# Rescheduling of startup loads, the SGU gate's v normalisation, and the query and key steps of the attention head groups in a hand-synchronised trunk kernel

A Trainium2 kernel in raw Bass, reviewed for correctness before it was run.

## The reference

~~~python
import math
import jax
import jax.numpy as jnp
from jax import lax
import numpy as np
D_MODEL = 1024
BATCH = 1
SEQ = 512
DEPTH = 2
DEC_BATCH = 1
DEC_SEQ = 64
PAST_LEN = 1024
CHUNK = 64
N_MIXERS = 2
N_A = (DEPTH + 1) // 2
N_B = DEPTH // 2
SGU_CHUNK = 128
D_SGU = 2 * D_MODEL
SGU_GROUP_DIM = 128
SGU_GROUPS = D_SGU // SGU_GROUP_DIM
N_HEADS = 16
Q_LORA = 384
KV_LORA = 256
NOPE_DIM = 64
ROPE_DIM = 32
V_DIM = 64
QK_DIM = NOPE_DIM + ROPE_DIM
ATTN_SCALE = 1.0 / math.sqrt(QK_DIM)
ROPE_BASE = 10000.0
Q_BLOCK = 128
D_FF = 4 * D_MODEL
EPS = 1e-6
NEG_INF = -1e30
kernel_name = 'streaming_sgu_mla_hybrid_step'
def rms_norm(x, g):
    xf = x.astype(jnp.float32)
    y = xf * lax.rsqrt(jnp.mean(xf * xf, axis=-1, keepdims=True) + EPS)
    return (y * g.astype(jnp.float32)).astype(x.dtype)
def rope(x, pos):
    half = ROPE_DIM // 2
    inv = ROPE_BASE ** (-jnp.arange(half, dtype=jnp.float32) / half)
    ang = pos.astype(jnp.float32)[:, None] * inv[None, :]
    ang = ang.reshape((ang.shape[0],) + (1,) * (x.ndim - 3) + (half,))
    cos, sin = jnp.cos(ang), jnp.sin(ang)
    xf = x.astype(jnp.float32)
    x1, x2 = xf[..., :half], xf[..., half:]
    return jnp.concatenate([x1 * cos - x2 * sin, x1 * sin + x2 * cos], axis=-1).astype(x.dtype)
def chunk_causal_mask(n):
    c = jnp.arange(n) // CHUNK
    return c[:, None] >= c[None, :]
def sgu_mixer(h, w_in, norm_g, w_s, b_s, w_out, rows):
    B, S, _ = h.shape
    z = jax.nn.gelu(h @ w_in, approximate=False)
    u, v = jnp.split(z, 2, axis=-1)
    v = rms_norm(v, norm_g)
    ws = w_s[:, :rows, :rows] * chunk_causal_mask(rows).astype(w_s.dtype)[None]
    vg = v.reshape(B, S // rows, rows, SGU_GROUPS, SGU_GROUP_DIM)
    mixed = jnp.einsum('gij,bcjgd->bcigd', ws, vg) + b_s[:, :rows].T[None, None, :, :, None]
    y = u * mixed.reshape(B, S, D_SGU)
    return y @ w_out, v
def mla_project(h, pos, w_in, q_norm_g, kv_norm_g, w_uq, q_nope_g, q_rope_g, k_rope_g):
    B, S, _ = h.shape
    a = h @ w_in
    c_q, c_kv, k_r = jnp.split(a, [Q_LORA, Q_LORA + KV_LORA], axis=-1)
    c_q = rms_norm(c_q, q_norm_g)
    c_kv = rms_norm(c_kv, kv_norm_g)
    k_r = rope(rms_norm(k_r, k_rope_g), pos)
    q = (c_q @ w_uq).reshape(B, S, N_HEADS, QK_DIM)
    q_nope = rms_norm(q[..., :NOPE_DIM], q_nope_g)
    q_rope = rope(rms_norm(q[..., NOPE_DIM:], q_rope_g), pos)
    return q_nope, q_rope, c_kv, k_r
def mla_expand(c_kv, w_ukv, k_nope_g):
    B, S, _ = c_kv.shape
    kv = (c_kv @ w_ukv).reshape(B, S, N_HEADS, NOPE_DIM + V_DIM)
    k_nope = rms_norm(kv[..., :NOPE_DIM], k_nope_g)
    return k_nope, kv[..., NOPE_DIM:]
def mla_attend(q_nope, q_rope, k_nope, k_rope, v, mask):
    s = (jnp.einsum('bqhd,bkhd->bhqk', q_nope, k_nope, preferred_element_type=jnp.float32)
         + jnp.einsum('bqhr,bkr->bhqk', q_rope, k_rope, preferred_element_type=jnp.float32)) * ATTN_SCALE
    if mask is not None:
        s = jnp.where(mask, s, NEG_INF)
    p = jax.nn.softmax(s, axis=-1).astype(v.dtype)
    return jnp.einsum('bhqk,bkhd->bqhd', p, v)
def mla_prompt_attention(q_nope, q_rope, k_nope, k_rope, v):
    B, S = q_nope.shape[:2]
    nq = S // Q_BLOCK
    qn_b = q_nope.reshape(B, nq, Q_BLOCK, N_HEADS, NOPE_DIM).transpose(1, 0, 2, 3, 4)
    qr_b = q_rope.reshape(B, nq, Q_BLOCK, N_HEADS, ROPE_DIM).transpose(1, 0, 2, 3, 4)
    k_chunk = jnp.arange(S) // CHUNK
    def one_block(args):
        bi, qn, qr = args
        q_chunk = (bi * Q_BLOCK + jnp.arange(Q_BLOCK)) // CHUNK
        mask = k_chunk[None, :] <= q_chunk[:, None]
        return mla_attend(qn, qr, k_nope, k_rope, v, mask[None, None])
    o = lax.map(one_block, (jnp.arange(nq), qn_b, qr_b))
    return o.transpose(1, 0, 2, 3, 4).reshape(B, S, N_HEADS * V_DIM)
def sqrelu_mlp(h, w_up, w_down):
    return jnp.square(jax.nn.relu(h @ w_up)) @ w_down
def setup_inputs(seed: int = 0) -> dict:
    key = jax.random.key(seed)
    ks = jax.random.split(key, 24)
    def nrm(k, shape, scale):
        return jax.random.normal(k, shape, jnp.float32) * scale
    def gain(k, shape):
        return 1.0 + 0.1 * jax.random.normal(k, shape, jnp.float32)
    return {
        'x_prompt': nrm(ks[0], (BATCH, SEQ, D_MODEL), 1.0),
        'x_sample': nrm(ks[1], (DEC_BATCH, DEC_SEQ, D_MODEL), 1.0),
        'cache_kv_latent': nrm(ks[2], (N_B, DEC_BATCH, PAST_LEN, KV_LORA), 1.0),
        'cache_k_rope': nrm(ks[3], (N_B, DEC_BATCH, PAST_LEN, ROPE_DIM), 1.0),
        'mix_norm_g': gain(ks[4], (DEPTH, D_MODEL)),
        'mlp_norm_g': gain(ks[5], (DEPTH, D_MODEL)),
        'sgu_w_in': nrm(ks[6], (N_A, D_MODEL, 2 * D_SGU), D_MODEL ** -0.5),
        'sgu_norm_g': gain(ks[7], (N_A, D_SGU)),
        'sgu_w_s': nrm(ks[8], (N_A, SGU_GROUPS, SGU_CHUNK, SGU_CHUNK), 0.5 * SGU_CHUNK ** -0.5),
        'sgu_b_s': gain(ks[9], (N_A, SGU_GROUPS, SGU_CHUNK)),
        'sgu_w_out': nrm(ks[10], (N_A, D_SGU, D_MODEL), D_SGU ** -0.5),
        'mla_w_in': nrm(ks[11], (N_B, D_MODEL, Q_LORA + KV_LORA + ROPE_DIM), D_MODEL ** -0.5),
        'mla_q_norm_g': gain(ks[12], (N_B, Q_LORA)),
        'mla_kv_norm_g': gain(ks[13], (N_B, KV_LORA)),
        'mla_w_uq': nrm(ks[14], (N_B, Q_LORA, N_HEADS * QK_DIM), Q_LORA ** -0.5),
        'mla_w_ukv': nrm(ks[15], (N_B, KV_LORA, N_HEADS * (NOPE_DIM + V_DIM)), KV_LORA ** -0.5),
        'mla_q_nope_g': gain(ks[16], (N_B, NOPE_DIM)),
        'mla_q_rope_g': gain(ks[17], (N_B, ROPE_DIM)),
        'mla_k_nope_g': gain(ks[18], (N_B, NOPE_DIM)),
        'mla_k_rope_g': gain(ks[19], (N_B, ROPE_DIM)),
        'mla_w_o': nrm(ks[20], (N_B, N_HEADS * V_DIM, D_MODEL), (N_HEADS * V_DIM) ** -0.5),
        'mlp_w_up': nrm(ks[21], (DEPTH, D_MODEL, D_FF), D_MODEL ** -0.5),
        'mlp_w_down': nrm(ks[22], (DEPTH, D_FF, D_MODEL), D_FF ** -0.5),
    }
def reference(x_prompt, x_sample, cache_kv_latent, cache_k_rope, mix_norm_g, mlp_norm_g,
              sgu_w_in, sgu_norm_g, sgu_w_s, sgu_b_s, sgu_w_out,
              mla_w_in, mla_q_norm_g, mla_kv_norm_g, mla_w_uq, mla_w_ukv,
              mla_q_nope_g, mla_q_rope_g, mla_k_nope_g, mla_k_rope_g, mla_w_o,
              mlp_w_up, mlp_w_down):
    n_prompt = x_prompt.shape[1]
    n_new = x_sample.shape[1]
    pos_prompt = jnp.arange(n_prompt)
    pos_sample = PAST_LEN + jnp.arange(n_new)
    xp, xs = x_prompt, x_sample
    lat_p, kr_p, lat_s, kr_s, sgu_v_s = [], [], [], [], []
    for i in range(DEPTH):
        j = i // N_MIXERS
        hp = rms_norm(xp, mix_norm_g[i])
        hs = rms_norm(xs, mix_norm_g[i])
        if i % N_MIXERS == 0:
            sgu_w = (sgu_w_in[j], sgu_norm_g[j], sgu_w_s[j], sgu_b_s[j], sgu_w_out[j])
            mp, _ = sgu_mixer(hp, *sgu_w, SGU_CHUNK)
            ms, v_new = sgu_mixer(hs, *sgu_w, n_new)
            sgu_v_s.append(v_new)
        else:
            proj = (mla_w_in[j], mla_q_norm_g[j], mla_kv_norm_g[j], mla_w_uq[j],
                    mla_q_nope_g[j], mla_q_rope_g[j], mla_k_rope_g[j])
            qn, qr, c, kr = mla_project(hp, pos_prompt, *proj)
            kn, v = mla_expand(c, mla_w_ukv[j], mla_k_nope_g[j])
            mp = mla_prompt_attention(qn, qr, kn, kr, v) @ mla_w_o[j]
            lat_p.append(c)
            kr_p.append(kr)
            qn, qr, c, kr = mla_project(hs, pos_sample, *proj)
            c_all = jnp.concatenate([cache_kv_latent[j], c], axis=1)
            kr_all = jnp.concatenate([cache_k_rope[j], kr], axis=1)
            kn, v = mla_expand(c_all, mla_w_ukv[j], mla_k_nope_g[j])
            o = mla_attend(qn, qr, kn, kr_all, v, None)
            ms = o.reshape(o.shape[0], n_new, N_HEADS * V_DIM) @ mla_w_o[j]
            lat_s.append(c)
            kr_s.append(kr)
        xp = xp + mp
        xs = xs + ms
        xp = xp + sqrelu_mlp(rms_norm(xp, mlp_norm_g[i]), mlp_w_up[i], mlp_w_down[i])
        xs = xs + sqrelu_mlp(rms_norm(xs, mlp_norm_g[i]), mlp_w_up[i], mlp_w_down[i])
    new_kv_latent_prompt = jnp.stack(lat_p)
    new_k_rope_prompt = jnp.stack(kr_p)
    new_kv_latent_sample = jnp.stack(lat_s)
    new_k_rope_sample = jnp.stack(kr_s)
    new_sgu_v_sample = jnp.stack(sgu_v_s)
    return (xp, xs, new_kv_latent_prompt, new_k_rope_prompt, new_kv_latent_sample, new_k_rope_sample, new_sgu_v_sample)
_drawn_inputs = setup_inputs
def setup_inputs(seed=0):
    import zlib
    import numpy as np
    out = dict(_drawn_inputs(seed))
    spreads = {}
    factors = {'cache_k_rope': 3.539,
     'mla_q_norm_g': 8.0,
     'mla_q_nope_g': 8.0,
     'mla_q_rope_g': 8.0,
     'mla_k_nope_g': 8.0}
    for name, (base, spread) in spreads.items():
        noise = np.random.default_rng([zlib.crc32(name.encode()), seed]).standard_normal(out[name].shape)
        drawn = base * np.exp(spread * noise) if base else spread * noise
        out[name] = jnp.asarray(drawn.astype(out[name].dtype))
    for name, factor in factors.items():
        out[name] = (out[name] * factor).astype(out[name].dtype)
    return out
~~~

## The kernel before

This version passed the check below.

Parts that the change does not touch are left out, as marked.

~~~python
from contextlib import ExitStack
import numpy as np
import concourse.bass as bass
from concourse import mybir
F32 = mybir.dt.float32
F32R = mybir.dt.float32r
ALU = mybir.AluOpType
ACT = mybir.ActivationFunctionType
AX_X = mybir.AxisListType.X
P = 128
D = 1024
KD = D // P
SEQ, DEC, PAST = 512, 64, 1024
T = SEQ + DEC
TH = T // 2
NT = 5
ROWS = [P] * 4 + [DEC]
CHUNK = 64
DS = 2 * D
GROUPS = DS // P
DFF = 4 * D
HEADS, NOPE, ROPE, VD = 16, 64, 32, 64
QK = NOPE + ROPE
QL, KL = 384, 256
KEYS = SEQ + PAST + DEC
KT_N = 13
SKEYS = PAST + DEC
EPS = 1e-6
MASKED = -1e30
SCALE = 1.0 / float(QK) ** 0.5
HG = 4
NG = HEADS // HG
UNIT = 1024
SLOTS = 4
SCRATCH = 26112
U_V = 0
U_SGU = 16
U_MLP0 = 48
U_IN = 112
U_GRP = 120
U_O = 136
U_MLP1 = 144
UNITS = 208
F_SGU, F_MLP0, F_O, F_MLP1 = 0, 32, 96, 104
B_SGU, B_MLP0, B_O, B_MLP1 = 0, 16, 48, 56
PROMPT = [("prompt", h, b) for h in range(HG) for b in range(4)]
ITEMS = PROMPT[:3] + [("sample", 0, 0), ("sample", 1, 0)] + PROMPT[3:]
NI = len(ITEMS)
SAMPLE_ITEM = 3
PIECES = []
# ... lines 51 to 55 left out
NP = len(PIECES)
EVEN_PIECES = (NP + 1) // 2
RING = 3
SCORE_BANK, PIECE_BANK, OUT_BANK = 0, 3, 6
OUTS = [("prompt", 0), ("sample", 0), ("prompt", 1), ("prompt", 2), ("sample", 1), ("prompt", 3)]
NO = len(OUTS)
# ... lines 62 to 84 left out
ORDER = attention_order()
ACT_ORDER = []
# ... lines 87 to 107 left out
SCORE_PLAN = score_banks()
def build_trunk(nc, xt, gains, stream, ws, bs, sgu_gcol, sgu_grow, cache_ct, cache_krt, lat_g, q_nope_g,
                q_rope_g, k_nope_g, rope_cs, mask_rows, out_x, out_kv, out_kr, out_v):
    with ExitStack() as ctx:
        sem_of = lambda name: ctx.enter_context(nc.semaphore(name))
# ... lines 113 to 133 left out
        LAT = QL + KL + ROPE
# ... lines 135 to 203 left out
        ps = ctx.enter_context(nc.psum_tensor("ps", [P, 8, 512], F32))
# ... lines 205 to 289 left out
        TILE_BANKS = (2, 0)
        STAT = 7
        SETUPS = 6
        CONSTS = 6
        def halves(a):
            return a.rearrange("p (n c) -> p n c", n=2)
        def tile_psum(slot):
            b = TILE_BANKS[slot]
            return ps[:, b:b + 2, 0:TH]
# ... lines 299 to 328 left out
            item, tiles = PIECES[p]
            w = len(tiles) * P
            eng.wait_ge(piece_turned, g * NP + (p + 1))
            if p >= RING:
                eng.wait_ge(pv_done, g * NP + (p - RING + 1))
            copy(turned[:, p % RING, 0:w], ps[:, PIECE_BANK + p % RING, 0:w]).then_inc(piece_set, 1)
        def piece_set(p):
            return piece_odd if p % 2 else piece_even
        def pieces_by(p):
            return NP - EVEN_PIECES if p % 2 else EVEN_PIECES
        block = ctx.enter_context(nc.Block())
        @block.sync
        def _(sp):
            for u in range(SLOTS):
                sp.dma_start(raw[:, u, :], stream[u]).then_inc(raw_loaded[u], 16)
            with sp.Fori(1, UNITS // SLOTS, 1) as i:
                for u in range(SLOTS):
                    sp.wait_ge(split_lo, (i - 1) * SLOTS + u + 1)
                    sp.dma_start(raw[:, u, :], stream[i * SLOTS + u]).then_inc(raw_loaded[u], 16)
        @block.gpsimd
        def _(pool):
            loads, units = pool.alloc_register("loads"), pool.alloc_register("units")
            nc.gpsimd.memset(ident[:], 0.0).then_inc(ident_zero, 1)
            nc.gpsimd.memset(ones[:], 1.0).then_inc(ones_set, 1)
            nc.gpsimd.memset(var_tok[:], 1.0).then_inc(set_up, 1)
            nc.gpsimd.memset(ss_v[:], 1.0).then_inc(set_up, 1)
            nc.gpsimd.memset(ss_lat[:], 1.0).then_inc(set_up, 1)
            nc.gpsimd.memset(ss_q[:], 1.0).then_inc(set_up, 1)
            nc.gpsimd.memset(ss_k[:], 1.0).then_inc(set_up, 1)
            pool.wait_ge(ident_zero, 1)
            nc.gpsimd.affine_select(out=ident[:], in_=ident[:], compare_op=ALU.not_equal, fill=1.0, base=0,
                                    pattern=[[-1, P]], channel_multiplier=1).then_inc(ident_set, 1)
            def split(u, n, i, first=False):
# ... lines 362 to 366 left out
                pool.wait_ge(raw_loaded[u], 16 if first else loads)
                nc.gpsimd.tensor_scalar(w_hi[:, u, :], raw[:, u, :], 1.0, 0.0, ALU.mult, ALU.add).then_inc(split_hi, 1)
                pool.wait_ge(split_hi, n + 1)
                nc.gpsimd.tensor_tensor(w_lo[:, u, :], raw[:, u, :], w_hi[:, u, :].bitcast(F32),
# ... lines 371 to 388 left out
            with pool.Fori(0, NG, 1) as g:
# ... lines 390 to 400 left out
                for tiles, rows in ((slice(0, 4), P), (slice(4, 5), DEC)):
                    nc.gpsimd.tensor_tensor(q_tok[0:rows, tiles, :, NOPE:QK], rope_a[0:rows, tiles],
                                            rope_b[0:rows, tiles], ALU.add).then_inc(q_ready, 1)
                for u in range(SLOTS):
                    split(u, g * SLOTS + (U_GRP + SLOTS + u), g + (U_GRP + SLOTS) // SLOTS)
# ... lines 406 to 409 left out
        def _(pe):
# ... lines 411 to 431 left out
            H = (h_hi, h_lo)
            HID = (hid_hi, hid_lo)
# ... lines 434 to 476 left out
            with pe.Fori(0, 2, 1) as half:
# ... lines 478 to 480 left out
                with pe.Fori(0, 2, 1) as i:
                    for u in range(4):
# ... lines 483 to 486 left out
                        pe.wait_ge(tok_read, 10 + 20)
                        pe.wait_ge(vn_ready, g * 2 + 2)
                        pe.wait_ge(mix_read, g * 2 + 2)
                        b = 4 + 2 * (u % 2)
# ... lines 491 to 553 left out
            def head_group(g, first):
# ... lines 555 to 586 left out
                for j in range(KT_N):
                    r = key_rows(j)
                    keys = slice(key_at(j), key_at(j) + r)
                    if j >= 4:
                        pe.wait_ge(k_ready, g * KT_N + (j - 3))
                    elif j == 3:
                        pe.wait_ge(q_read, g * NT + NT)
                    elif j and not first:
                        pe.wait_ge(hid_ready, g * 2 + B_O)
                    for k in range(2):
                        w = slice(k * 512, (k + 1) * 512)
                        last = three(ps[0:r, key_bank(j), :], cT_hi[:, k, keys], cT_lo[:, k, keys],
                                     w_hi[:, 3, w], w_lo[:, 3, w], k == 0, k == 1)
                    last.then_inc(kv_done if j < KT_N - 1 else unit_done, 1)
                    if j >= 3:
                        turn_keys(j - 3)
# ... lines 603 to 626 left out
                def score(i):
                    _, a, blk = ITEMS[i]
                    (bank,), (before,) = SCORE_PLAN[("score", i)]
                    if before is None:
                        pe.wait_ge(qT_set, g * NT + NT)
                        if bank == SCORE_BANK + 2:
                            pe.wait_ge(k_ready, g * KT_N + (KT_N - 1))
                    elif before[0] == "gather":
                        pe.wait_ge(hid_ready, g * 2 + (B_O + 1))
                    else:
                        pe.wait_ge(probs_set, g * NI + (before[1] + 1))
# ... lines 638 to 643 left out
                def score_samples():
                    pe.wait_ge(kT_set, g * KT_N + KT_N)
                    for pair in range(2):
                        def part(pair, hh, kt, width):
# ... lines 648 to 710 left out
                if first:
                    pe.wait_ge(rows_loaded, 48)
                pe.wait_ge(kT_set, g * KT_N + 4)
                for step, n in ORDER:
                    if step == "score":
# ... lines 716 to 729 left out
            gather(1, NG - 1)
            pe.wait_ge(hid_ready, B_O + 8)
            with pe.Fori(0, 2, 1) as i:
                for u in range(4):
# ... lines 734 to 736 left out
        def _(dve):
            def norm_stats(s):
                dve.wait_ge(stat_summed, s + 1)
                nc.vector.tensor_scalar(var_tok[:, 0:4], ps[:, STAT, 0:4], 1.0 / D, EPS, ALU.mult,
                                        ALU.add).then_inc(var_set, 1)
                nc.vector.tensor_scalar(var_tok[0:DEC, 4:5], ps[0:DEC, STAT, 4:5], 1.0 / D, EPS, ALU.mult,
                                        ALU.add).then_inc(var_set, 1)
                dve.wait_ge(var_set, 2 * s + 2)
                nc.vector.reciprocal(inv_tok[:], var_tok[:]).then_inc(inv_set, 1)
            def norm_diagonal(s):
                dve.wait_ge(rms_set, s + 1)
# ... lines 748 to 752 left out
            def clear_sums():
                nc.vector.memset(sq_sum[:], 0.0).then_inc(sq_added, 1)
            def next_operand(m, slot, s):
                dve.wait_ge(h_hi_set, m + (8 * s + 1))
                xm, hm, lm = x[:, ds(m, 1), :], h_hi[:, ds(m, 1), :], h_lo[:, ds(m, 1), :]
# ... lines 758 to 761 left out
                dve.wait_ge(sq_added, m + (9 * s + 1))
                nc.vector.tensor_tensor(sq_sum[:], sq_sum[:], act_t[:, slot, :], ALU.add).then_inc(sq_added, 1)
            def add_to_x(u, m, f, n):
                dve.wait_ge(unit_done, n + 1)
                dve.wait_ge(tile_read, f + 2)
                xm = x[:, ds(m, 1), :].rearrange("p o (n c) -> p (o n) c", n=2)
                nc.vector.tensor_tensor(xm, tile_psum(u % 2), xm, ALU.add).then_inc(tile_read, 1)
            nc.vector.memset(ws_sb[CHUNK:P, :, 0:CHUNK], 0.0).then_inc(set_up, 1)
            dve.wait_ge(gains_loaded, 16)
            clear_sums()
            for k in range(KD):
                next_operand(k, k % 2, 0)
            dve.wait_ge(set_up, SETUPS)
            dve.wait_ge(ident_set, 1)
            norm_stats(0)
            norm_diagonal(0)
            dve.wait_ge(const_loaded, 16 * CONSTS)
            dve.wait_ge(ss_v_set, 4 * NT)
            nc.vector.reduce_sum(ss_v1[:], ss_v[:], AX_X).then_inc(rms_v_step, 1)
            dve.wait_ge(rms_v_step, 1)
            nc.vector.tensor_scalar(ss_v1[:], ss_v1[:], 1.0 / DS, EPS, ALU.mult, ALU.add).then_inc(rms_v_step, 1)
            dve.wait_ge(rms_v_step, 2)
            nc.vector.reciprocal(ss_v1[:], ss_v1[:]).then_inc(rms_v_step, 1)
            dve.wait_ge(rms_v_set, 1)
            dve.wait_ge(rms_bc_set, 2)
            def gate(half):
                dve.wait_ge(half_loaded, half * 48 + 48)
                with dve.Fori(0, 2, 1) as i:
                    for u in range(4):
                        slot = u % 2
                        m = i * 4 + u
                        g = i * 4 + (half * 8 + u)
                        f = i * 4 + (half * 16 + u)
                        for tiles, r in ((slice(0, 4), P), (slice(4, 5), DEC)):
                            n = tiles.stop - tiles.start
                            nc.vector.tensor_tensor(vn[0:r, slot, tiles, :], v[0:r, tiles, ds(g * P, P)],
                                                    rms_v[0:r, tiles].unsqueeze(2).broadcast_to([r, n, P]),
                                                    ALU.mult).then_inc(vn_ready, 1)
                        dve.wait_ge(unit_done, f + (U_SGU + 1))
                        nc.vector.tensor_tensor(halves(act_t[:, slot, :]), tile_psum(slot), halves(rms_bc[:]),
                                                ALU.mult).then_inc(tile_read, 1)
                        dve.wait_ge(mix_done, g + 1)
                        b = 4 + 2 * slot
                        bias = b_bc[:, ds(m, 1), :]
                        nc.vector.scalar_tensor_tensor(
                            out=mixed[:, 0:SEQ].rearrange("p (c i) -> p c i", c=4),
                            in0=ps[:, b, :].rearrange("p (c i) -> p c i", c=4), scalar=sgu_g[:, ds(g, 1)],
                            in1=bias.broadcast_to([P, 4, P]), op0=ALU.mult, op1=ALU.add).then_inc(mix_read, 1)
                        nc.vector.scalar_tensor_tensor(
                            out=mixed[:, SEQ:T].unsqueeze(1), in0=ps[:, b + 1:b + 2, 0:DEC],
                            scalar=sgu_g[:, ds(g, 1)], in1=bias[:, :, 0:DEC], op0=ALU.mult,
                            op1=ALU.add).then_inc(mix_read, 1)
                        dve.wait_ge(u_set, g + 1)
                        dve.wait_ge(mix_read, g * 2 + 6)
                        nc.vector.tensor_tensor(mixed[:], mixed[:], act_t[:, slot, :], ALU.mult).then_inc(y_set, 1)
                        dve.wait_ge(hid_hi_set, g + 1)
                        nc.vector.tensor_tensor(hid_lo[:, ds(m, 1), :], mixed[:].unsqueeze(1),
                                                hid_hi[:, ds(m, 1), :].bitcast(F32),
                                                ALU.subtract).then_inc(hid_ready, 1)
            def project_back(f0, n0, last_s=None):
                if last_s is not None:
# ... lines 823 to 830 left out
            nc.vector.scalar_tensor_tensor(out=v_out[:], in0=v[0:DEC, 4, :], scalar=rms_v[0:DEC, 4:5],
                                           in1=v_out[:], op0=ALU.mult, op1=ALU.mult).then_inc(v_out_set, 1)
            project_back(8, U_SGU + 8)
            gate(1)
            project_back(24, U_SGU + 24, last_s=1)
            def mlp(f0, n0, b0, s, spread_n, last_s):
# ... lines 837 to 839 left out
                def up(q):
                    with dve.Fori(0, 2, 1) as i:
                        for u in range(4):
# ... lines 843 to 848 left out
                            nc.vector.tensor_tensor(hid_lo[:, ds(m, 1), :], act_t[:, u % 2, :].unsqueeze(1),
                                                    hid_hi[:, ds(m, 1), :].bitcast(F32),
                                                    ALU.subtract).then_inc(hid_ready, 1)
                with dve.Fori(0, 3, 1) as q:
                    up(q)
# ... lines 854 to 858 left out
            half = ROPE // 2
            nc.vector.memset(krr[:, :, 0:NOPE], 0.0).then_inc(krr_step, 1)
            nc.vector.scalar_tensor_tensor(out=gq_col[0:NOPE, :], in0=gq_col[0:NOPE, :], scalar=SCALE,
                                           in1=gk_col[0:NOPE, :], op0=ALU.mult, op1=ALU.mult).then_inc(gq_step, 1)
            nc.vector.memset(gq_col[NOPE:QK, :], SCALE).then_inc(gq_step, 1)
            nc.vector.tensor_tensor(cs_q[:, 0], cs_sb[:, 0], gq_row[:].unsqueeze(1).broadcast_to([P, NT, ROPE]),
                                    ALU.mult).then_inc(gq_step, 1)
# ... lines 866 to 875 left out
            def norm_latents(which, steps, roots, sums_wanted):
                parts = [(0, QL), (QL, KL), (QL + KL, ROPE)]
                dve.wait_ge(ss_lat_set, sums_wanted)
                for w in which:
                    nc.vector.tensor_scalar(ss_lat[:, w, :], ss_lat[:, w, :], 1.0 / parts[w][1], EPS, ALU.mult,
                                            ALU.add).then_inc(lat_step, 1)
                dve.wait_ge(lat_step, steps + len(which))
                lo, hi = which[0], which[-1] + 1
                nc.vector.reciprocal(ss_lat[:, lo:hi, :], ss_lat[:, lo:hi, :]).then_inc(lat_step, 1)
                dve.wait_ge(rms_lat_set, roots)
                for w in which:
# ... lines 887 to 903 left out
            def rotate_rope_key():
                dve.wait_ge(lat_ready, 3 * NT)
                for tiles, r in ((slice(0, 4), P), (slice(4, 5), DEC)):
                    k_in = lat[0:r, tiles, QL + KL:QL + KL + ROPE]
                    a, b = rope_a[0:r, tiles, 0, :], rope_b[0:r, tiles, 0, :]
                    nc.vector.tensor_tensor(a, k_in, cs_sb[0:r, 0, tiles, :], ALU.mult).then_inc(krr_step, 1)
                    nc.vector.tensor_tensor(b[:, :, 0:half], k_in[:, :, half:ROPE], cs_sb[0:r, 1, tiles, 0:half],
                                            ALU.mult).then_inc(krr_step, 1)
# ... lines 912 to 914 left out
                for tiles, r in ((slice(0, 4), P), (slice(4, 5), DEC)):
                    nc.vector.tensor_tensor(krr[0:r, tiles, NOPE:QK], rope_a[0:r, tiles, 0, :],
                                            rope_b[0:r, tiles, 0, :], ALU.add).then_inc(krr_step, 1)
            norm_latents((0,), 0, 1, NT)
            split_latents(range(0, NT))
            norm_latents((1, 2), 2, 2, 3 * NT)
            def gather(pair, g):
                kt = g * 2 + pair
                prompt, sample = gather_psum(pair)
                dve.wait_ge(hid_hi_set, kt + (B_O + 1))
                nc.vector.tensor_tensor(hid_lo[:, ds(kt, 1), 0:SEQ], prompt,
                                        hid_hi[:, ds(kt, 1), 0:SEQ].bitcast(F32), ALU.subtract)
                nc.vector.tensor_tensor(hid_lo[:, ds(kt, 1), SEQ:T], sample,
                                        hid_hi[:, ds(kt, 1), SEQ:T].bitcast(F32), ALU.subtract).then_inc(hid_ready, 1)
            dve.wait_ge(gq_step, 5)
            def head_group(g, first):
                if first:
                    split_latents(range(NT, 2 * NT))
                    rotate_rope_key()
                else:
                    gather(1, g - 1)
                for t in range(NT):
                    r = ROWS[t]
                    dve.wait_ge(q_sq_set, g * NT + (t + 1))
                    nc.vector.reduce_sum(ss_q[0:r, t].rearrange("p h s -> p (h s)"),
                                         q_sq[0:r, t % 2, :].rearrange("p (s c) -> p s c", c=ROPE),
                                         AX_X).then_inc(q_step_d, 1)
                dve.wait_ge(q_step_d, g * 9 + 5)
                nc.vector.tensor_tensor(ss_q2[:], ss_q[:, :, :, 0], ss_q[:, :, :, 1], ALU.add).then_inc(q_step_d, 1)
                dve.wait_ge(q_step_d, g * 9 + 6)
                nc.vector.tensor_scalar(ss_q[:, :, :, 0:2], ss_q2[:].unsqueeze(3).broadcast_to([P, NT, HG, 2]),
                                        1.0 / NOPE, EPS, ALU.mult, ALU.add).then_inc(q_step_d, 1)
                nc.vector.tensor_scalar(ss_q[:, :, :, 2], ss_q[:, :, :, 2], 1.0 / ROPE, EPS, ALU.mult,
                                        ALU.add).then_inc(q_step_d, 1)
                dve.wait_ge(q_step_d, g * 9 + 8)
                nc.vector.reciprocal(ss_q[:], ss_q[:]).then_inc(q_step_d, 1)
                def norm_keys(j):
                    r = key_rows(j)
                    dve.wait_ge(rms_k_set, g * KT_N + (j + 1))
                    if j >= 3:
                        dve.wait_ge(k_turned, g * KT_N + (j - 2))
                    nc.vector.tensor_tensor(
                        k_norm[0:r, j % 3], ps[0:r, key_bank(j), 0:HG * NOPE].rearrange("p (h c) -> p h c", h=HG),
                        rms_k[0:r, j % 2].unsqueeze(2).broadcast_to([r, HG, NOPE]), ALU.mult).then_inc(k_ready, 1)
                def take_queries(t):
                    r = ROWS[t]
                    dve.wait_ge(q_turned, g * NT + (t + 1))
                    nc.vector.tensor_scalar(
                        qT[0:QK, :, cols(t)], ps[0:QK, t % 2, :].rearrange("p (h c) -> p h c", h=HG)[:, :, 0:r],
                        gq_col[0:QK, 0:1], None, ALU.mult).then_inc(qT_set, 1)
                for j in range(KT_N):
                    r = key_rows(j)
                    base = g * (3 * KT_N) + 3 * j
                    dve.wait_ge(k_sq_set, g * KT_N + (j + 1))
                    nc.vector.reduce_sum(ss_k[0:r, j % 2], k_sq[0:r, j % 2].rearrange("p (h c) -> p h c", h=HG),
                                         AX_X).then_inc(k_step, 1)
                    if j >= 1:
                        norm_keys(j - 1)
                    dve.wait_ge(k_step, base + 1)
                    nc.vector.tensor_scalar(ss_k[:, j % 2], ss_k[:, j % 2], 1.0 / NOPE, EPS, ALU.mult,
                                            ALU.add).then_inc(k_step, 1)
                    dve.wait_ge(k_step, base + 2)
                    nc.vector.reciprocal(ss_k[:, j % 2], ss_k[:, j % 2]).then_inc(k_step, 1)
                    if 7 <= j < 7 + NT:
                        take_queries(j - 7)
                norm_keys(KT_N - 1)
                def row_max(i, scores):
                    dve.wait_ge(scored, g * NI + (i + 1))
                    at = stat_of(i)
                    nc.vector.reduce_max(neg_max[:, at:at + 1], scores, AX_X, negate=True).then_inc(max_set, 1)
                for step, n in ORDER:
                    if step == "score":
                        w = (ITEMS[n][2] + 1) * P
                        row_max(n, ps[:, SCORE_PLAN[(step, n)][0][0], 0:w])
                    elif step == "samples":
                        row_max(SAMPLE_ITEM, sample_scores(0))
                        dve.wait_ge(probs_set, g * NI + (SAMPLE_ITEM + 1))
                        row_max(SAMPLE_ITEM + 1, sample_scores(1))
                    elif step == "turn" and n % 2:
                        take_piece(dve, nc.vector.tensor_copy, n, g, piece_odd)
                    elif step == "pv":
                        item, tiles = PIECES[n]
                        kind, a, blk = ITEMS[item]
# ... lines 998 to 1002 left out
                        dve.wait_ge(probs_set, g * NI + (item + 1))
                        nc.vector.reciprocal(inv_sums[:, i0:end], sums[:, i0:end]).then_inc(inv_sums_set, 1)
                        dve.wait_ge(inv_sums_set, g * NO + (o + 1))
                        dve.wait_ge(pv_done, g * NP + (n + 1))
# ... lines 1007 to 1013 left out
                        else:
                            nc.vector.tensor_scalar(o_tok[0:DEC, a, 4, 0:VD], ps[0:DEC, out_bank(o), 0:VD],
                                                    inv_sums[0:DEC, i0:end], None, ALU.mult)
                            nc.vector.tensor_scalar(o_tok[0:DEC, a, 4, VD:2 * VD], ps[DEC:2 * DEC, out_bank(o), 0:VD],
                                                    inv_sums[DEC:2 * DEC, i0:end], None,
                                                    ALU.mult).then_inc(o_read, 1)
                    elif step == "gather":
                        gather(n, g)
            head_group(0, True)
            with dve.Fori(1, NG, 1) as g:
                head_group(g, False)
            gather(1, NG - 1)
            project_back(F_O, U_O, last_s=3)
            mlp(F_MLP1, U_MLP1, B_MLP1, 3, 2, None)
        @block.scalar
        def _(act):
            act.dma_start(gains_sb[:], gains).then_inc(gains_loaded, 16)
            for k in range(KD):
                act.dma_start(x[:, k, :], xt[:, k, :]).then_inc(x_loaded[k], 16)
            for dst, src in ((sgu_g[:], sgu_gcol),
                             (v_out[:], sgu_grow.partition_broadcast(DEC)),
                             (gq_row[:], q_rope_g.partition_broadcast(P)),
                             (gq_col[0:NOPE, :], q_nope_g), (gk_col[0:NOPE, :], k_nope_g),
                             (cs_sb[:], rope_cs)):
                act.dma_start(dst, src).then_inc(const_loaded, 16)
            def load_half(half):
                at = slice(8 * half, 8 * half + 8)
                act.dma_start(ws_sb[0:CHUNK, :, :], ws[0:CHUNK, at, :]).then_inc(half_loaded, 16)
                act.dma_start(ws_sb[CHUNK:P, :, CHUNK:P], ws[CHUNK:P, at, CHUNK:P]).then_inc(half_loaded, 16)
                act.dma_start(b_bc[:], bs[at, :].partition_broadcast(P)).then_inc(half_loaded, 16)
            load_half(0)
            def operand_and_square(m, slot, s):
                nc.scalar.activation(h_hi[:, ds(m, 1), :], x[:, ds(m, 1), :], ACT.Copy,
                                     scale=gains_sb[:, s, ds(m, 1)]).then_inc(h_hi_set, 1)
                nc.scalar.activation(act_t[:, slot, :].unsqueeze(1), x[:, ds(m, 1), :], ACT.Square).then_inc(x_sq, 1)
            def norm_root(s):
                act.wait_ge(inv_set, s + 1)
                nc.scalar.activation(rms_tok[:], inv_tok[:], ACT.Sqrt).then_inc(rms_set, 1)
            def norm_take(n):
                act.wait_ge(rms_spread, n + 1)
                nc.scalar.copy(rms_bc[:, 0:SEQ], ps[:, 5, :]).then_inc(rms_bc_set, 1)
                nc.scalar.copy(rms_bc[:, SEQ:T], ps[:, 6, 0:DEC]).then_inc(rms_bc_set, 1)
            act.wait_ge(gains_loaded, 16)
            for k in range(KD):
                act.wait_ge(x_loaded[k], 16)
                if k >= 2:
                    act.wait_ge(sq_added, k)
                operand_and_square(k, k % 2, 0)
            norm_root(0)
            norm_take(0)
            act.wait_ge(rms_set, 1)
            act.wait_ge(set_up, SETUPS)
            with act.Fori(0, 2, 1) as c2:
                for parity in range(2):
                    c = c2 * 2 + parity
                    for t in range(NT):
                        r = ROWS[t]
                        if t < NT - 1:
                            act.wait_ge(tok_done, c * 4 + (t + 1))
                        else:
                            act.wait_ge(unit_done, c * 4 + 4)
                        vc = v[0:r, t, ds(c * 512, 512)]
                        nc.scalar.activation(vc, ps[0:r, bank_of(parity, t), :], ACT.Gelu,
                                             scale=rms_tok[0:r, t:t + 1]).then_inc(tok_read, 1)
                        act.wait_ge(tok_read, c * 5 + (10 + t + 1))
                        nc.scalar.activation(junk[0:r, :], vc, ACT.Square,
                                             accum_out=ss_v[0:r, t, ds(c, 1)]).then_inc(ss_v_set, 1)
            act.wait_ge(rms_v_step, 3)
            nc.scalar.activation(rms_v[:], ss_v1[:], ACT.Sqrt).then_inc(rms_v_set, 1)
            def gate(half):
                with act.Fori(0, 2, 1) as i:
                    for u in range(4):
# ... lines 1086 to 1089 left out
                        act.wait_ge(y_set, g + 1)
                        nc.scalar.copy(hid_hi[:, ds(m, 1), :], mixed[:].unsqueeze(1)).then_inc(hid_hi_set, 1)
            def operands(s, f0):
                with act.Fori(0, 2, 1) as i:
# ... lines 1094 to 1100 left out
            act.wait_ge(v_out_set, 1)
            act.dma_start(out_v, v_out[:]).then_inc(stored, 16)
            gate(1)
            operands(1, 24)
            def mlp(f0, b0, n_sq, s, spread_n, last_s):
                norm_root(s)
                norm_take(spread_n)
                with act.Fori(0, 4, 1) as q:
                    with act.Fori(0, 2, 1) as i:
                        for u in range(4):
# ... lines 1111 to 1114 left out
                            act.wait_ge(hid_sq, q * 8 + m + (n_sq + 1))
                            nc.scalar.copy(hid_hi[:, ds(m, 1), :], act_t[:, u % 2, :].unsqueeze(1)).then_inc(
                                hid_hi_set, 1)
                if last_s is not None:
                    operands(last_s, f0 + 56)
            mlp(F_MLP0, B_MLP0, 0, 1, 1, 2)
            act.dma_start(cache_raw[:], cache_ct).then_inc(cache_loaded, 16)
            act.dma_start(lat_g_bc[:], lat_g.partition_broadcast(P)).then_inc(cache_loaded, 16)
            act.wait_ge(cache_loaded, 32)
            for k in range(2):
# ... lines 1125 to 1160 left out
            act.dma_start(kT[NOPE:QK, :, SEQ:SEQ + PAST],
                          cache_krt.unsqueeze(1).broadcast_to([ROPE, HG, PAST])).then_inc(rows_loaded, 16)
            act.dma_start(kT[QK:QK + 1, :, 0:SEQ], mask_rows[0:1]).then_inc(rows_loaded, 16)
            act.dma_start(qT[QK:QK + 1, :, 0:SEQ], mask_rows[1:2]).then_inc(rows_loaded, 16)
            def take_rope_key():
                act.wait_ge(kr_turned, 1)
                nc.scalar.copy(kT[NOPE:QK, :, 0:SEQ],
                               ps[NOPE:QK, 0:1, :].broadcast_to([ROPE, HG, SEQ])).then_inc(kr_set, 1)
                act.wait_ge(kr_turned, 2)
                nc.scalar.copy(kT[NOPE:QK, :, SEQ + PAST:KEYS],
                               ps[NOPE:QK, 1:2, 0:DEC].broadcast_to([ROPE, HG, DEC])).then_inc(kr_set, 1)
                act.wait_ge(lat_ready, 3 * NT)
                act.wait_ge(krr_step, 9)
# ... lines 1174 to 1176 left out
                act.dma_start(out_kr[0:SEQ, :].rearrange("(t p) c -> p t c", p=P),
                              krr[:, 0:4, NOPE:QK]).then_inc(stored, 16)
                act.dma_start(out_kr[SEQ:T, :], krr[0:DEC, 4, NOPE:QK]).then_inc(stored, 16)
            def gather(pair, g):
                kt = g * 2 + pair
# ... lines 1182 to 1184 left out
                nc.scalar.copy(hid_hi[:, ds(kt, 1), 0:SEQ], prompt)
                nc.scalar.copy(hid_hi[:, ds(kt, 1), SEQ:T], sample).then_inc(hid_hi_set, 1)
            def head_group(g, first):
                if first:
# ... lines 1189 to 1191 left out
                for t in range(NT):
# ... lines 1193 to 1197 left out
                    if t >= 2:
                        act.wait_ge(q_step_d, g * 9 + (t - 1))
                    nc.scalar.activation(q_sq[0:r, t % 2, :], ps[0:r, t, 0:HG * QK], ACT.Square).then_inc(q_sq_set, 1)
                    nc.scalar.copy(q_tok[0:r, t].rearrange("p h c -> p (h c)"),
                                   ps[0:r, t, 0:HG * QK]).then_inc(q_read, 1)
                def key_root(j):
                    act.wait_ge(k_step, g * (3 * KT_N) + (3 * j + 3))
                    nc.scalar.activation(rms_k[:, j % 2], ss_k[:, j % 2], ACT.Sqrt).then_inc(rms_k_set, 1)
                def take_keys(j):
                    r = key_rows(j)
                    act.wait_ge(k_turned, g * KT_N + (j + 1))
                    for hh in range(2):
                        to = kT[0:NOPE].rearrange("p (a b) n -> p a b n", b=2)[:, :, hh, key_at(j):key_at(j) + r]
                        last = nc.scalar.copy(to, ps[hh * NOPE:(hh + 1) * NOPE, 3 + j % 2, 0:2 * P].rearrange(
                            "p (a c) -> p a c", a=2)[:, :, 0:r])
                    last.then_inc(kT_set, 1)
                for j in range(KT_N):
                    r = key_rows(j)
                    b = key_bank(j)
                    if j < KT_N - 1:
                        act.wait_ge(kv_done, g * (KT_N - 1) + (j + 1))
                    else:
                        act.wait_ge(unit_done, g * 4 + (U_GRP + 4))
                    if j >= 2:
                        act.wait_ge(k_step, g * (3 * KT_N) + (3 * (j - 2) + 1))
                    nc.scalar.activation(k_sq[0:r, j % 2, :], ps[0:r, b, 0:HG * NOPE], ACT.Square).then_inc(k_sq_set, 1)
                    if j >= 1:
                        key_root(j - 1)
                    nc.scalar.copy(vals[0:r, j, :], ps[0:r, b, HG * NOPE:512]).then_inc(vals_set, 1)
                    if j == 0:
                        act.wait_ge(q_step_d, g * 9 + 9)
                        nc.scalar.activation(rms_q[:], ss_q[:], ACT.Sqrt).then_inc(rms_q_set, 1)
                    if j >= 4:
                        take_keys(j - 4)
                    if first and j == 5:
                        take_rope_key()
                key_root(KT_N - 1)
                take_keys(KT_N - 4)
                def exponentials(i, dst, src):
                    act.wait_ge(max_set, g * NI + (i + 1))
                    at = stat_of(i)
                    nc.scalar.activation(dst, src, ACT.Exp, bias=neg_max[:, at:at + 1],
                                         accum_out=sums[:, at:at + 1]).then_inc(probs_set, 1)
                for step, n in ACT_ORDER:
                    if step == "score":
                        _, a, blk = ITEMS[n]
                        i = 4 * a + blk
                        w = (blk + 1) * P
                        if i >= RING:
                            before = max(p for p, (item, _) in enumerate(PIECES) if item == ITEMS.index(PROMPT[i - RING]))
                            act.wait_ge(piece_turned, g * NP + (before + 1))
                        exponentials(n, probs[:, i % RING, 0:w], ps[:, SCORE_PLAN[(step, n)][0][0], 0:w])
                    elif step == "samples":
                        for pair in range(2):
                            exponentials(SAMPLE_ITEM + pair, probs_s[:, pair, :], sample_scores(pair))
                    elif step == "key":
                        take_keys(n)
                    elif step == "turn" and n % 2 == 0:
# ... lines 1256 to 1264 left out
            with act.Fori(0, KD, 1) as m:
                act.wait_ge(tile_read, m + (F_MLP1 + 56 + 3))
                act.dma_start(out_x[:, ds(m, 1), :], x[:, ds(m, 1), :]).then_inc(stored, 16)
            act.wait_ge(stored, 16 * (5 + KD))
def _units(*blocks):
    out = []
# ... lines 1271 to 1325 left out
def kernel(**inputs):
# ... lines 1327 to 1352 left out
    for name, value in arrays.items():
        arrays[name] = value = np.ascontiguousarray(value)
        args[name] = nc.dram_tensor(name, value.shape, mybir.dt.from_np(value.dtype), kind="ExternalInput").ap()
    for name, shape in outs.items():
        args[name] = nc.dram_tensor(name, shape, F32, kind="ExternalOutput").ap()
# ... lines 1358 to 1364 left out
~~~

## The change

The change aims to shorten stalls without altering the arithmetic. The odd tiles of `x` load from the sync queue while the scalar queue loads the even ones, and the constant and first-half SGU loads are issued only after the first norm's operands. In the gate, the normalised `v` of the next group is made one step ahead into the other `vn` slot while TensorE mixes the current one, with an added `hid_ready` wait for the single `mixed` buffer. In each head group the four query-norm steps are woven between the first key tile's steps, ScalarE takes the query root one key tile later, and it takes each turned key one tile sooner.

~~~diff
--- before.py
+++ after.py
@@ -340,8 +340,9 @@
         @block.sync
         def _(sp):
             for u in range(SLOTS):
                 sp.dma_start(raw[:, u, :], stream[u]).then_inc(raw_loaded[u], 16)
+                sp.dma_start(x[:, 2 * u + 1, :], xt[:, 2 * u + 1, :]).then_inc(x_loaded[2 * u + 1], 16)
             with sp.Fori(1, UNITS // SLOTS, 1) as i:
                 for u in range(SLOTS):
                     sp.wait_ge(split_lo, (i - 1) * SLOTS + u + 1)
                     sp.dma_start(raw[:, u, :], stream[i * SLOTS + u]).then_inc(raw_loaded[u], 16)
@@ -783,25 +784,32 @@
             dve.wait_ge(rms_v_step, 2)
             nc.vector.reciprocal(ss_v1[:], ss_v1[:]).then_inc(rms_v_step, 1)
             dve.wait_ge(rms_v_set, 1)
             dve.wait_ge(rms_bc_set, 2)
+            def norm_v(g, slot):
+                for tiles, r in ((slice(0, 4), P), (slice(4, 5), DEC)):
+                    n = tiles.stop - tiles.start
+                    nc.vector.tensor_tensor(vn[0:r, slot, tiles, :], v[0:r, tiles, ds(g * P, P)],
+                                            rms_v[0:r, tiles].unsqueeze(2).broadcast_to([r, n, P]),
+                                            ALU.mult).then_inc(vn_ready, 1)
             def gate(half):
                 dve.wait_ge(half_loaded, half * 48 + 48)
                 with dve.Fori(0, 2, 1) as i:
                     for u in range(4):
                         slot = u % 2
                         m = i * 4 + u
                         g = i * 4 + (half * 8 + u)
                         f = i * 4 + (half * 16 + u)
-                        for tiles, r in ((slice(0, 4), P), (slice(4, 5), DEC)):
-                            n = tiles.stop - tiles.start
-                            nc.vector.tensor_tensor(vn[0:r, slot, tiles, :], v[0:r, tiles, ds(g * P, P)],
-                                                    rms_v[0:r, tiles].unsqueeze(2).broadcast_to([r, n, P]),
-                                                    ALU.mult).then_inc(vn_ready, 1)
+                        if u == 0:
+                            norm_v(g, slot)
                         dve.wait_ge(unit_done, f + (U_SGU + 1))
                         nc.vector.tensor_tensor(halves(act_t[:, slot, :]), tile_psum(slot), halves(rms_bc[:]),
                                                 ALU.mult).then_inc(tile_read, 1)
+                        if u < 3:
+                            norm_v(g + 1, 1 - slot)
                         dve.wait_ge(mix_done, g + 1)
+                        if u:
+                            dve.wait_ge(hid_ready, g)
                         b = 4 + 2 * slot
                         bias = b_bc[:, ds(m, 1), :]
                         nc.vector.scalar_tensor_tensor(
                             out=mixed[:, 0:SEQ].rearrange("p (c i) -> p c i", c=4),
@@ -938,17 +946,22 @@
                     dve.wait_ge(q_sq_set, g * NT + (t + 1))
                     nc.vector.reduce_sum(ss_q[0:r, t].rearrange("p h s -> p (h s)"),
                                          q_sq[0:r, t % 2, :].rearrange("p (s c) -> p s c", c=ROPE),
                                          AX_X).then_inc(q_step_d, 1)
-                dve.wait_ge(q_step_d, g * 9 + 5)
-                nc.vector.tensor_tensor(ss_q2[:], ss_q[:, :, :, 0], ss_q[:, :, :, 1], ALU.add).then_inc(q_step_d, 1)
-                dve.wait_ge(q_step_d, g * 9 + 6)
-                nc.vector.tensor_scalar(ss_q[:, :, :, 0:2], ss_q2[:].unsqueeze(3).broadcast_to([P, NT, HG, 2]),
-                                        1.0 / NOPE, EPS, ALU.mult, ALU.add).then_inc(q_step_d, 1)
-                nc.vector.tensor_scalar(ss_q[:, :, :, 2], ss_q[:, :, :, 2], 1.0 / ROPE, EPS, ALU.mult,
-                                        ALU.add).then_inc(q_step_d, 1)
-                dve.wait_ge(q_step_d, g * 9 + 8)
-                nc.vector.reciprocal(ss_q[:], ss_q[:]).then_inc(q_step_d, 1)
+                def query_step(n):
+                    if n == 0:
+                        dve.wait_ge(q_step_d, g * 9 + 5)
+                        nc.vector.tensor_tensor(ss_q2[:], ss_q[:, :, :, 0], ss_q[:, :, :, 1],
+                                                ALU.add).then_inc(q_step_d, 1)
+                    elif n == 1:
+                        dve.wait_ge(q_step_d, g * 9 + 6)
+                        nc.vector.tensor_scalar(ss_q[:, :, :, 0:2], ss_q2[:].unsqueeze(3).broadcast_to([P, NT, HG, 2]),
+                                                1.0 / NOPE, EPS, ALU.mult, ALU.add).then_inc(q_step_d, 1)
+                        nc.vector.tensor_scalar(ss_q[:, :, :, 2], ss_q[:, :, :, 2], 1.0 / ROPE, EPS, ALU.mult,
+                                                ALU.add).then_inc(q_step_d, 1)
+                    else:
+                        dve.wait_ge(q_step_d, g * 9 + 8)
+                        nc.vector.reciprocal(ss_q[:], ss_q[:]).then_inc(q_step_d, 1)
                 def norm_keys(j):
                     r = key_rows(j)
                     dve.wait_ge(rms_k_set, g * KT_N + (j + 1))
                     if j >= 3:
@@ -969,13 +982,19 @@
                     nc.vector.reduce_sum(ss_k[0:r, j % 2], k_sq[0:r, j % 2].rearrange("p (h c) -> p h c", h=HG),
                                          AX_X).then_inc(k_step, 1)
                     if j >= 1:
                         norm_keys(j - 1)
+                    else:
+                        query_step(0)
                     dve.wait_ge(k_step, base + 1)
                     nc.vector.tensor_scalar(ss_k[:, j % 2], ss_k[:, j % 2], 1.0 / NOPE, EPS, ALU.mult,
                                             ALU.add).then_inc(k_step, 1)
+                    if j == 0:
+                        query_step(1)
                     dve.wait_ge(k_step, base + 2)
                     nc.vector.reciprocal(ss_k[:, j % 2], ss_k[:, j % 2]).then_inc(k_step, 1)
+                    if j == 0:
+                        query_step(2)
                     if 7 <= j < 7 + NT:
                         take_queries(j - 7)
                 norm_keys(KT_N - 1)
                 def row_max(i, scores):
@@ -1027,22 +1046,15 @@
             mlp(F_MLP1, U_MLP1, B_MLP1, 3, 2, None)
         @block.scalar
         def _(act):
             act.dma_start(gains_sb[:], gains).then_inc(gains_loaded, 16)
-            for k in range(KD):
+            for k in range(0, KD, 2):
                 act.dma_start(x[:, k, :], xt[:, k, :]).then_inc(x_loaded[k], 16)
-            for dst, src in ((sgu_g[:], sgu_gcol),
-                             (v_out[:], sgu_grow.partition_broadcast(DEC)),
-                             (gq_row[:], q_rope_g.partition_broadcast(P)),
-                             (gq_col[0:NOPE, :], q_nope_g), (gk_col[0:NOPE, :], k_nope_g),
-                             (cs_sb[:], rope_cs)):
-                act.dma_start(dst, src).then_inc(const_loaded, 16)
             def load_half(half):
                 at = slice(8 * half, 8 * half + 8)
                 act.dma_start(ws_sb[0:CHUNK, :, :], ws[0:CHUNK, at, :]).then_inc(half_loaded, 16)
                 act.dma_start(ws_sb[CHUNK:P, :, CHUNK:P], ws[CHUNK:P, at, CHUNK:P]).then_inc(half_loaded, 16)
                 act.dma_start(b_bc[:], bs[at, :].partition_broadcast(P)).then_inc(half_loaded, 16)
-            load_half(0)
             def operand_and_square(m, slot, s):
                 nc.scalar.activation(h_hi[:, ds(m, 1), :], x[:, ds(m, 1), :], ACT.Copy,
                                      scale=gains_sb[:, s, ds(m, 1)]).then_inc(h_hi_set, 1)
                 nc.scalar.activation(act_t[:, slot, :].unsqueeze(1), x[:, ds(m, 1), :], ACT.Square).then_inc(x_sq, 1)
@@ -1058,8 +1070,15 @@
                 act.wait_ge(x_loaded[k], 16)
                 if k >= 2:
                     act.wait_ge(sq_added, k)
                 operand_and_square(k, k % 2, 0)
+            for dst, src in ((sgu_g[:], sgu_gcol),
+                             (v_out[:], sgu_grow.partition_broadcast(DEC)),
+                             (gq_row[:], q_rope_g.partition_broadcast(P)),
+                             (gq_col[0:NOPE, :], q_nope_g), (gk_col[0:NOPE, :], k_nope_g),
+                             (cs_sb[:], rope_cs)):
+                act.dma_start(dst, src).then_inc(const_loaded, 16)
+            load_half(0)
             norm_root(0)
             norm_take(0)
             act.wait_ge(rms_set, 1)
             act.wait_ge(set_up, SETUPS)
@@ -1223,17 +1242,16 @@
                     nc.scalar.activation(k_sq[0:r, j % 2, :], ps[0:r, b, 0:HG * NOPE], ACT.Square).then_inc(k_sq_set, 1)
                     if j >= 1:
                         key_root(j - 1)
                     nc.scalar.copy(vals[0:r, j, :], ps[0:r, b, HG * NOPE:512]).then_inc(vals_set, 1)
-                    if j == 0:
+                    if j == 1:
                         act.wait_ge(q_step_d, g * 9 + 9)
                         nc.scalar.activation(rms_q[:], ss_q[:], ACT.Sqrt).then_inc(rms_q_set, 1)
-                    if j >= 4:
-                        take_keys(j - 4)
+                    if j >= 3:
+                        take_keys(j - 3)
                     if first and j == 5:
                         take_rope_key()
                 key_root(KT_N - 1)
-                take_keys(KT_N - 4)
                 def exponentials(i, dst, src):
                     act.wait_ge(max_set, g * NI + (i + 1))
                     at = stat_of(i)
                     nc.scalar.activation(dst, src, ACT.Exp, bias=neg_max[:, at:at + 1],
~~~

## The check

The check is the build for the chip, then a run in the instruction-level simulator with its race detector on. The run must end, and the outputs must be finite and agree with the reference within bounds. The ways it can end:

A. it passes
B. a data race: two accesses to the same memory (SBUF, PSUM or DRAM) that nothing orders, a PSUM bank conflict among them
C. a semaphore race: a wait that different increments can meet, or an increment or clear that is not ordered with a wait and can change what the wait sees
D. deadlock or hang: instructions wait on each other for ever, whether the build finds the cycle, the simulator stops, or the run times out
E. NaN or inf turns up in an output or on the way
F. wrong values: finite, but they differ from the reference by more than the check allows
G. a read of memory that was never written or still holds another tile's data, or an access out of bounds
H. the build refuses the kernel: no space, an operand or instruction that the hardware rules do not allow, or a check of the builder such as low-precision accumulation
I. the chip stops the program with an error

## The review, before the run

**`mixed` in the gate (single buffer).** The old order ran `norm_v(g)` after the `hid_lo` subtraction of g-1. `wait_ge(mix_done, g + 1)` then proved, through `vn_ready` and TensorE, that this read of `mixed` had finished. With the prefetch, `vn` for g is written before that subtraction, so the proof is lost for u = 1..3.
- `if u: dve.wait_ge(hid_ready, g)` replaces it. `hid_ready` rises once per g from base `B_SGU = 0`, and `B_MLP0 = 16` confirms that the gates add 16 in all. Value g is therefore exactly the subtraction of g-1, in half 1 as well.
- At u = 0, `norm_v(g, slot)` still follows the earlier subtraction, so the old chain holds.
- ScalarE's read of `mixed` is covered by the `hid_hi_set` wait.

**`vn` slots.** `norm_v(g + 1, 1 - slot)` overwrites what mix g-1 read. VectorE waited for `mix_done` >= g in step g-1. At u = 0, slot 0 was last read by mix g-2, also already waited for. This holds across the trip boundary and between halves.

**`vn_ready` counts.** Each trip makes groups u = 0 (at its start) and u = 1..3 (by prefetch), two increments each. After `norm_v(g)` the count is 2g+2, which is TensorE's wait. `u < 3` caps the index at 15.

**Gate deadlock.** TensorE's unit for g does not need `vn`, and mix g needs only increments already issued. There is no cycle.

**`act_t`.** The old read at g-2 is ordered by `y_set`, then `hid_hi_set`, before the write at g. `tile_read` counts do not change.

**Query steps.** `q_step_d` still goes 5, 6, 8, 9 within a group, in program order and with the same waits. Key tile 0 needs only ScalarE's j = 0 square, which does not wait on the queries. ScalarE's wait for 9 at j = 1 follows `k_sq` 1 and `key_root(0)`, so VectorE can pass j = 0 and norm key 0. `ss_q`, `ss_q2` and `ss_k` do not overlap.

**What the old j = 0 wait also ordered.** ScalarE now writes `k_sq[1]`, `rms_k[0]` and `vals[1]` before the query wait.
- `k_sq[1]` was last reduced for tile 11, and the earlier `key_root(11)` waited on `k_step` past that.
- `rms_k[0]` was last read by `norm_keys(12)`. `key_root(0)` waits for a `k_step` that VectorE raises after it.
- `vals[1]` was read by the previous group's PV matmuls, which precede the new `kv_done` on TensorE.

**`take_keys`.** The old loop took 0..8, with 9 after it; the new loop takes 0..9 at j = 3..12. `kT_set` totals match, and the `"key"` steps keep the rest. At ScalarE step j it waits for `turn_keys(j - 3)`, which TensorE issues right after key matmul j. Reaching step j+1 already required matmul j+1, which follows that turn, so no new cycle arises across steps.
- Within step 5 `take_rope_key` now follows `take_keys(2)`, which needs only `norm_keys(2)` and earlier takes.
- - In step 12 `take_keys(9)` precedes `key_root(12)`, but `turn_keys(9)` needs only `norm_keys(9)` and earlier takes.
- Banks 3 and 4 are drained sooner, never later.

**Loads.** The two queues cover tiles 0..7 once each. Each `x_loaded[k]` has one increment of 16, and ScalarE waits on every one. Constants still reach 96 before `const_loaded` is waited for, and `half_loaded` reaches 48. Their issue on ScalarE comes before `norm_root(0)` and depends on nothing that needs the constants. The `ws_sb` memset and DMAs touch disjoint blocks.

**Values.** Same operations, shapes and operands; no new memory is read before it is written. Loop-register expressions are of forms already used.

**Least trusted place.** The ScalarE key loop, because the TensorE lines that turn queries and rope keys are not shown. A query turn placed before key matmul 1 completes would deadlock. `take_queries` starting at j = 7 and the reuse of banks 0 and 1 make that implausible.

Chances: A 88, B 5, C 1, D 3, E 0.5, F 1, G 0.5, H 1, I 0.

Forecast: A.

## The result

The version passed the check.

## An earlier try

An earlier version of this change failed with a data race:

~~~text
RaceCondition: Single-core race (core 0)
WRITE(mixed_75) without proper synchronization with prior op READ(mixed_75) which is DVE instruction #38, but this WRITE is only synchronized with DVE instructions through #37.
Prior Instruction I-5978 : DVE TensorTensor out=[dt.float32r@hid_lo_55_set:R[DVE_tmp_5985][[4608, 128], [1, 576]]] in=[dt.float32@mixed_75_set:[[576, 128], [1, 576]], dt.float32@hid_hi_54_set:R[DVE_tmp_5983][[4608, 128], [1, 576]]] op=AluOpType.subtract  update:S[hid_ready]++1
Current Instruction I-6008 : DVE TensorScalarPtr out=[dt.float32@mixed_75_set:[[576, 128], [1, 512]]] in=[dt.float32@ps_set+3072:[[4096, 128], [1, 512]], dt.float32@sgu_g_92_set:R[DVE_tmp_6011][[16, 128], [1, 1]], dt.float32@b_bc_68_set:R[DVE_tmp_6013][[1024, 128], [0, 4], [1, 128]]] op0=AluOpType.mult reverse0=False op1=AluOpType.add reverse1=False apply_transpose=False is_tensor_scalar_addr=False is_scalar_tensor_tensor=True is_tensor_tensor_scan=False negate_second_output=False  update:S[mix_read]++1
~~~

From that version to this one:

~~~diff
--- before.py
+++ after.py
@@ -801,18 +801,20 @@
                         f = i * 4 + (half * 16 + u)
                         if u == 0:
                             norm_v(g, slot)
                         dve.wait_ge(unit_done, f + (U_SGU + 1))
                         nc.vector.tensor_tensor(halves(act_t[:, slot, :]), tile_psum(slot), halves(rms_bc[:]),
                                                 ALU.mult).then_inc(tile_read, 1)
                         if u < 3:
                             norm_v(g + 1, 1 - slot)
                         dve.wait_ge(mix_done, g + 1)
+                        if u:
+                            dve.wait_ge(hid_ready, g)
                         b = 4 + 2 * slot
                         bias = b_bc[:, ds(m, 1), :]
                         nc.vector.scalar_tensor_tensor(
                             out=mixed[:, 0:SEQ].rearrange("p (c i) -> p c i", c=4),
                             in0=ps[:, b, :].rearrange("p (c i) -> p c i", c=4), scalar=sgu_g[:, ds(g, 1)],
                             in1=bias.broadcast_to([P, 4, P]), op0=ALU.mult, op1=ALU.add).then_inc(mix_read, 1)
                         nc.vector.scalar_tensor_tensor(
                             out=mixed[:, SEQ:T].unsqueeze(1), in0=ps[:, b + 1:b + 2, 0:DEC],
                             scalar=sgu_g[:, ds(g, 1)], in1=bias[:, :, 0:DEC], op0=ALU.mult,
~~~

## Which parts matter

Each of these was run through the same check:

- the change without its part at lines 795 to 804 (from `for tiles, r in ((slice(0, 4), P), (slice(4, 5), DEC)):`) of the kernel before: passed the check

## Why

**`mixed` in the gate.** This is the one place where a run shows how close the change came to failing. `mixed` has a single buffer. In each step VectorE writes it with the two `scalar_tensor_tensor` instructions, and last reads it in the `hid_lo` subtraction that ends in `.then_inc(hid_ready, 1)`.

In the old order, the two `vn` products for g came after the subtraction of g-1 on VectorE. TensorE waits `pe.wait_ge(vn_ready, g * 2 + 2)` before mixing, so `dve.wait_ge(mix_done, g + 1)` also proved that the subtraction had completed.

With the prefetch, for u = 1..3 those products are issued in step g-1 ahead of the subtraction, and `mix_done` proves nothing about it. The latest proof left comes through `y_set` and `hid_hi_set`, and it reaches only the multiply just before the subtraction. That agrees with the tool's wording: the write is "only synchronized with DVE instructions through #37", while the read is #38.

The earlier try had this gap and failed. The only difference to the passing version is `if u: dve.wait_ge(hid_ready, g)`. Step g-1 raises `hid_ready` to g, counting from `B_SGU = 0`, so the wait is exact. At u = 0 `norm_v(g, slot)` still follows the previous subtraction, so the old proof stands.

A wait for g-1 would leave the same race. A wait for g + 1 would sit in code order before the subtraction that supplies it, and VectorE would wait on itself. Neither was run.

The run of the change without its part at lines 795 to 804 keeps the old gate order and has no `hid_ready` wait. It passed, so the need for the wait comes from the prefetch, and the other parts of the change hold without the new gate.

**`vn` and its counts.** `norm_v(g + 1, 1 - slot)` overwrites the slot that mix g-1 read. Step g-1 has already waited for `mix_done` at g. Each trip makes four groups, one at u = 0 and three by `if u < 3`, with two increments each, so the count after group g is 2g + 2. Without the bound, the next trip's first group would be made twice and the counts would drift (not run).

**Query and key steps.** `q_step_d` still rises 5, 6, 8, 9 behind the same waits. ScalarE waits for 9 at j = 1, and in code order that wait comes after its first two `k_sq` squares and after `key_root(0)`. These are what VectorE needs from ScalarE's key loop to reach `query_step(2)` and pass `norm_keys(0)`. `take_keys(j - 3)` for j = 3..12 takes 0..9, the same set as before. Keeping `take_keys(KT_N - 4)` as well would have raised `kT_set` once too often per group (not run).

**Loads.** Even and odd tiles of `x` together cover 0..7, each with its own `x_loaded[k]` and one increment of 16. The totals of `const_loaded` and `half_loaded` are unchanged.

**Not settled.** The startup loads, the query steps and the key steps were never run apart from each other. The margins of the key loop partly lie in left-out lines. There only the passes speak. No run shows whether the flagged race would have changed any value.

## On a chip

No run on a chip is shown. The skill page "PSUM — Partial Sum Buffer" says that two engines on one bank and quadrant at once raise an error and spoil data, so the earlier `take_keys` drains rest on their `k_turned` waits holding under real timing. Whether the new order is faster is also open: the skill page on DMA says that issuing from two queues saves only issue time.

## The review in hindsight

The forecast was right, and the step that decided it was the first paragraph of the review. It noticed that moving `norm_v` ahead of the subtraction removes a proof that `wait_ge(mix_done, g + 1)` used to carry for free. It named the three steps affected, and checked that `wait_ge(hid_ready, g)` is exactly the subtraction of g-1, in both halves. The earlier try shows that this was the live hazard: without that wait the detector stops at that read and that write.

The review put its least trust in ScalarE's key loop, because TensorE's turning lines were left out. That doubt was fair, and the passes answered it. No real flaw stands out in the counts it gave.

## What to carry to other kernels

When an instruction is moved earlier to prefetch, list every buffer whose reuse was ordered only because that instruction came later. A wait through another engine proves nothing about instructions issued after the one that fed it. Program order on the same engine did not satisfy the race detector for a write after a read, so rewriting a single buffer with a compute instruction needs a wait or an explicit drain that proves its earlier reads finished, such as a wait on the last reader's own semaphore. Then check the wait's value against the count at that trip, and check which trips still carry the old proof.
